# A change to a kernel

A Trainium2 kernel in Tile. Each change is traced through the code before it is run; then its result is given, and at the end why.

## The inputs

From the reference program:

~~~python
D_MODEL = 2048
BATCH = 1
SEQ = 256
DEPTH = 1
CHUNK = 64
D_MIX = D_MODEL
NORM_EPS = 1e-6
DSA_WIDTH = D_MIX // 2
DSA_HEAD_DIM = 128
DSA_HEADS = DSA_WIDTH // DSA_HEAD_DIM
IDX_HEADS = 16
IDX_DIM = 64
TOPK_MAX = 256
ROPE_THETA = 10000.0
RWKV_WIDTH = D_MIX - DSA_WIDTH
RWKV_HEAD_DIM = 64
RWKV_HEADS = RWKV_WIDTH // RWKV_HEAD_DIM
DECAY_LORA = 64
AICL_LORA = 64
GATE_LORA = 160
GN_EPS = 64e-5
N_GROUPS = 4
EXPERTS_PER_GROUP = 4
N_EXPERTS = N_GROUPS * EXPERTS_PER_GROUP
TOP_K_IN_GROUP = 2
D_EXPERT = 512
DSA_SPLITS = (DSA_WIDTH, DSA_WIDTH, DSA_WIDTH, IDX_HEADS * IDX_DIM, IDX_DIM, IDX_HEADS)
RWKV_SPLITS = (RWKV_WIDTH, DECAY_LORA, RWKV_WIDTH, RWKV_WIDTH, AICL_LORA, GATE_LORA)
DSA_COLS = sum(DSA_SPLITS)
RWKV_COLS = sum(RWKV_SPLITS)
IN_COLS = DSA_COLS + RWKV_COLS
DEPTH_2 = 2
HEAD_DIM = 128
EPS = 1e-6
DN_QK_HEADS = 8
DN_V_HEADS = 16
DN_DK = 128
DN_DV = 128
DN_CONV = 4
DN_CHUNK = 64
SW_HEADS = 8
SW_PATTERNS = ((128, 1), (512, 4), (2048, 16))
def setup_inputs(seed=0):
    out = dict(first_inputs(seed))
    for name, value in second_inputs(seed + 1).items():
        if name != "x":
            out[name + "_2"] = value
    return out
def setup_inputs(seed=0):
    import zlib
    import numpy as np
    out = dict(_drawn_inputs(seed))
    spreads = {}
    factors = {'q_gain': 4.986,
     'k_gain': 6.255,
     'k_k': 21.787,
     'ln_x_w': 12.994,
     'ln_x_b': 27.634,
     'b_route_group': 8.0,
     'b_route_expert': 23.059,
     'g_ffn': 4.313,
     'dn_norm_w_2': 23.272,
     'norm_w_2': 2.985}
    for name, (base, spread) in spreads.items():
        noise = np.random.default_rng([zlib.crc32(name.encode()), seed]).standard_normal(out[name].shape)
        drawn = base * np.exp(spread * noise) if base else spread * noise
        out[name] = __import__('jax').numpy.asarray(drawn.astype(out[name].dtype))
    for name, factor in factors.items():
        out[name] = (out[name] * factor).astype(out[name].dtype)
    return out
~~~

## The kernel

This version passes the check below. Parts that the changes do not touch are left out, as marked.

~~~python
import itertools
import math
from contextlib import ExitStack
import numpy as np
import concourse.bass as bass
import concourse.tile as tile
from concourse import mybir
F = mybir.dt.float32
R = mybir.dt.float32r
I32 = mybir.dt.int32
U8 = mybir.dt.uint8
BF = mybir.dt.bfloat16
AF = mybir.ActivationFunctionType
OP = mybir.AluOpType
AX = mybir.AxisListType.X
S = 256
D = 2048
KD = D // 128
MAGIC = float(0x5F3759DF)
# ... lines 20 to 37 left out
for _name, _w in (("g_mix", 16), ("g_ffn", 16), ("norm0", 16), ("norm1", 16), ("mu", 27), ("w0", 8),
# ... lines 39 to 63 left out
class Net:
    def __init__(self, ctx, tc, A):
# ... lines 66 to 69 left out
        self.hp = E(tc.tile_pool(name="hp", bufs=2))
# ... lines 71 to 79 left out
        self.jobs, self.ticking, self.every = [], False, 4
    def acc(self):
        return self.pa.tile([128, 512], F, name="acc", tag="acc")
# ... lines 83 to 113 left out
    def rsqrt(self, z, shape, tag, pool=None, bufs=None):
        nc = self.nc
        p, n = shape
# ... lines 117 to 123 left out
        for _ in range(3):
# ... lines 125 to 129 left out
    def transpose(self, out, in_):
        p = in_.shape[0]
# ... lines 132 to 140 left out
    def tick(self):
        if self.jobs and not self.ticking:
            self.ticking = True
            try:
                next(self.jobs[0])
            except StopIteration:
                self.jobs.pop(0)
            self.ticking = False
    @staticmethod
    def wait(n):
        for _ in range(n):
            yield
    def finish(self):
        while self.jobs:
            self.tick()
    def fetch(self, pool, src):
        w = pool.tile([128, 1024], F, name="w")
        self.nc.sync.dma_start(w[:, :src.shape[1]], src)
        return w
    def weights(self, src):
        nc = self.nc
        n = src.shape[1]
        wp, sp = next(self.ring)
        w = self.ahead.pop(0) if self.ahead else self.fetch(wp, src)
        wh = sp.tile([128, 1024], R, name="wh")
        wl = sp.tile([128, 1024], R, name="wl")
        self.split(wh[:, :n], wl[:, :n], w[:, :n])
        return wh, wl
    def project_ws(self, src, m=128, before=None):
        nc = self.nc
        ps = self.acc()[:m, :256]
        per = min(KD, 1024 // m)
        for k in range(KD):
# ... lines 174 to 180 left out
            hh, hl = self.hT(k)
            nc.tensor.matmul(ps, wh[:, s], hh, start=(k == 0), stop=False)
            nc.tensor.matmul(ps, wh[:, s], hl, start=False, stop=False)
            nc.tensor.matmul(ps, wl[:, s], hh, start=False, stop=(k == KD - 1))
        return ps
    def project_ts(self, src, pairs, lhs, before=None):
        nc = self.nc
        out = [self.acc(), self.acc()]
        for i in range(pairs):
# ... lines 190 to 192 left out
            for kk in range(2):
# ... lines 194 to 196 left out
                hh, hl = lhs(k)
                for t in range(2):
                    ts = slice(t * 128, t * 128 + 128)
                    nc.tensor.matmul(out[t], hh[:, ts], wh[:, s], start=(k == 0), stop=False)
                    nc.tensor.matmul(out[t], hh[:, ts], wl[:, s], start=False, stop=False)
                    nc.tensor.matmul(out[t], hl[:, ts], wh[:, s], start=False, stop=(k == 2 * pairs - 1))
        return out
    def project_h(self, w, before=None):
        return self.project_ts(lambda i: w[i // 2, :, i % 2 * 1024:i % 2 * 1024 + 1024], KD // 2, self.hT,
# ... lines 206 to 210 left out
    def new_hT(self):
        hh = [self.hp.tile([128, 8, S], R, name="hh") for _ in range(2)]
        hl = [self.hp.tile([128, 8, S], R, name="hl") for _ in range(2)]
        self.hT_tiles = (hh, hl)
    def hT(self, k):
        hh, hl = self.hT_tiles
        return hh[k // 8][:, k % 8], hl[k // 8][:, k % 8]
    def start_norm(self):
        self.ssq = self.sm.tile([128, 2, 4], F, name="ssq")
    def norm_chunk(self, j, gain):
# ... lines 221 to 225 left out
        if gain is None:
            return
        for kk in range(0, 4, 2):
# ... lines 229 to 233 left out
            for i in range(2):
                k = 4 * j + kk + i
                hh, hl = self.hT(k)
                self.split(hh, hl, pt[:, i], scale=self.col(gain, k))
# ... lines 238 to 252 left out
    def from_x(self, gain):
        self.new_hT()
        self.start_norm()
        if gain == "g_ffn":
            self.route_weights(self.sm, ("kf", "vf"))
        for j in range(4):
            self.norm_chunk(j, gain)
            if gain == "g_ffn":
                self.route_chunk(j)
        self.end_norm()
    def add_out(self, w, first, tiles, gain=None, last=False, parts=range(4)):
        nc = self.nc
        lhs = lambda k: (tiles[k // 2][0][:, k % 2], tiles[k // 2][1][:, k % 2])
        for j in parts:
            src = lambda i: w[j, (first + i) // 2, :, (first + i) % 2 * 1024:(first + i) % 2 * 1024 + 1024]
            out = self.project_ts(src, len(tiles), lhs)
# ... lines 269 to 271 left out
            if last:
                self.norm_chunk(j, gain)
                if gain == "g_ffn":
                    self.route_chunk(j)
    def tri_consts(self, pool):
        self.blkr = pool.tile([128, 128], R, name="blkr", bufs=1)
        self.nc.scalar.activation(self.blkr, self.c("blk16"), AF.Copy)
    def tri_blocks(self, a4, pool):
# ... lines 280 to 286 left out
        parts = pool.tile([128, 2, 64], R, name="tcp", bufs=1)
        self.split(parts[:, 0], parts[:, 1], cc.rearrange("p a b -> p (a b)"))
        rows = pool.tile([128, 2, 2, 8, 64], R, name="trows", bufs=1)
# ... lines 290 to 359 left out
        hp = bank4()
# ... lines 361 to 377 left out
    def pipeline(self, n, every, first, project, front, tri, back, between):
# ... lines 379 to 382 left out
        for s in range(n + 2):
            gens = []
            if s >= 2:
                gens.append(back(s - 2, fronts.pop(s - 2), inverses.pop(s - 2)))
            if 1 <= s <= n:
                gens.append(run(tri, inverses, s - 1, fronts[s - 1]))
            if s < n:
                gens.append(run(front, fronts, s, *given.pop(s)))
            self.jobs.append(self.threads(*gens))
# ... lines 392 to 394 left out
            self.finish()
# ... lines 396 to 417 left out
    def rwkv_buffers(self):
        nc, rp = self.nc, self.rp
        zero = lambda n, shape: (rp.tile([128] + shape, F, name=n, bufs=1))
# ... lines 421 to 436 left out
    def rwkv_lora(self):
# ... lines 438 to 442 left out
        for n in ("dg", "last"):
# ... lines 444 to 446 left out
            self.sg.append(d)
    def rwkv_project(self, p):
        return [self.shifted((kind, p), self.rj.tile([128, S], F, name=f"{kind}f", bufs=2)) for kind in ("k", "v", "r")]
    def rwkv_front(self, p, kf, vf, rf):
        nc, rp = self.nc, self.rp
        tmp = lambda n, shape=(128, S), **k: rp.tile(list(shape), F, name=n, **k)
# ... lines 453 to 455 left out
        sq = work("sq")
        nc.scalar.activation(sq, kf, AF.Square, scale=self.col("k_k", p))
# ... lines 458 to 547 left out
    def rwkv_back(self, p, front, inverse):
# ... lines 549 to 551 left out
        tmp = lambda n, shape=(128, S), **k: rp.tile(list(shape), F, name=n, **k)
        G, st = self.G[p % 3], self.st[p % 2]
        _, kr, vk, bon, ds = front
# ... lines 555 to 600 left out
        sq = tmp("ysq", tag="yw").rearrange("p (a b) -> p a b", a=4)
# ... lines 602 to 624 left out
    def y_pair(self, pool):
        yh = pool.tile([128, 2, S], R, name="yh", bufs=self.y_bufs)
        yl = pool.tile([128, 2, S], R, name="yl", bufs=self.y_bufs)
        self.y_tiles.append((yh, yl))
        return yh, yl
    def rope(self, dst, src, cos, sin, half, pool, tag):
        nc = self.nc
        n = src.shape[1]
# ... lines 633 to 676 left out
    def dsa_queries(self, j, out):
# ... lines 678 to 680 left out
        for t in range(2):
# ... lines 682 to 684 left out
            parts.append(qr)
# ... lines 686 to 695 left out
    def dsa_index(self):
        nc, dp = self.nc, self.dp
        self.sel = dp.tile([128, 2, S], F, name="sel")
        for t in range(2):
# ... lines 700 to 720 left out
            for _ in range(8):
                nc.vector.max(m8, sc[:, :n])
                nc.vector.match_replace(sc[:, :n], m8, sc[:, :n], TAKEN)
            nc.vector.tensor_scalar(self.sel[:, t, :n], sc[:, :n], 0.9 * TAKEN, NEG, op0=OP.is_gt, op1=OP.mult)
# ... lines 725 to 728 left out
    def dsa_heads(self, i, out, res):
        nc, dp = self.nc, self.dp
        m = dp.tile([128, 8], F, name="qm", bufs=2)
        q, qr = ([dp.tile([128, 4, 128], F, name=n, tag="w2", bufs=6) for _ in range(2)] for n in ("qa", "qb"))
# ... lines 733 to 756 left out
    def softmax(self, lg, pool):
        nc = self.nc
        heads = lg.shape[1]
# ... lines 760 to 768 left out
    def dsa_attend(self, j, qT, kT):
        nc, dp = self.nc, self.dp
        for h in range(0, 4, 2):
            po = self.bank().rearrange("p (a b) -> p a b", a=2)
            for t in range(2):
# ... lines 774 to 779 left out
                nc.vector.scalar_tensor_tensor(lg[:, :, :n], bank[:, :, :n], 128 ** -0.5,
                                               self.sel[:, t:t + 1, :n].to_broadcast([128, 2, n]),
# ... lines 782 to 803 left out
    def layer_mix(self):
        nc, A, pool = self.nc, self.A, self.tc.tile_pool
# ... lines 806 to 828 left out
        with pool(name="yp", bufs=6) as self.yp, pool(name="rj", bufs=1) as self.rj:
            self.rwkv_consts()
            with pool(name="dp", bufs=1) as self.dp:
# ... lines 832 to 834 left out
                self.qiT = [w4("qiT") for _ in range(2)]
                self.jobs += [self.dsa_keys(self.last), self.dsa_queries(0, queries)]
                self.jobs.append(self.dsa_queries(1, self.project_h(A["w_dsa"][1])))
                self.dsa_consts()
                self.jobs.append(self.dsa_index())
                self.vt = dp.tile([128, 2, 1024], F, name="vt")
                for j in range(2):
                    qk = [w4("qT"), w4("kT")]
                    for i in range(2):
                        self.jobs.append(self.dsa_heads(i, self.project_h(A["w_dsa"][4 + 2 * j + i]), qk[i]))
                    self.dsa_values(j)
                    self.jobs.append(self.dsa_attend(j, *qk))
                self.rwkv_lora()
                first = self.rwkv_project(0)
                self.finish()
# ... lines 850 to 866 left out
    def route_weights(self, pool, tags):
        wr = next(self.ring)[0].tile([128, 1024], F, name="w")
        self.nc.sync.dma_start(wr[:, :KD * 20], self.A["w_route"])
        self.wr = []
        for i in range(2):
            wh, wl = (pool.tile([128, S], R, name=f"wr{t}", tag=t, bufs=2)[:, :160] for t in tags)
            self.split(wh, wl, wr[:, 160 * i:160 * i + 160])
            self.wr.append((wh, wl))
        self.logits = self.sm.tile([128, S], F, name="rbc", bufs=1)[:20]
    def route_chunk(self, j):
        nc = self.nc
        wh, wl = self.wr[j // 2]
        ps = self.bank()[:20, :S]
        for k in range(4 * j, 4 * j + 4):
            s = slice(20 * (k % 8), 20 * (k % 8) + 20)
            hh, hl = self.hT(k)
            nc.tensor.matmul(ps, wh[:, s], hh, start=(k == 4 * j), stop=False)
            nc.tensor.matmul(ps, wl[:, s], hh, start=False, stop=False)
            nc.tensor.matmul(ps, wh[:, s], hl, start=False, stop=(k == 4 * j + 3))
        if j == 0:
            nc.scalar.activation(self.logits, ps, AF.Copy)
        else:
            nc.vector.tensor_tensor(out=self.logits, in0=ps, in1=self.logits, op=OP.add)
    def first_max(self, e, mx, out):
        nc, t_ = self.nc, self.route_tile
        bc4 = lambda a: a.to_broadcast([128, 2, 4])
        m, o = t_(out + "_m", (128, 2, 1)), t_(out, (128, 2, 4))
        nc.vector.tensor_tensor(out=o, in0=e, in1=bc4(mx), op=OP.is_equal)
        nc.vector.tensor_tensor(out=o, in0=o, in1=bc4(self.c("wgt4")[:, None, :]), op=OP.mult)
        nc.vector.tensor_reduce(out=m, in_=o, axis=AX, op=OP.max)
        nc.vector.tensor_tensor(out=o, in0=o, in1=bc4(m), op=OP.is_equal)
        return o
    def route_tile(self, name, shape, dt=F):
        return self.mp.tile(list(shape), dt, name=name, bufs=1)
    def reduced(self, x, op, out):
        m = self.route_tile(out, (128, 2, 1))
        self.nc.vector.tensor_reduce(out=m, in_=x, axis=AX, op=op)
        return m
    def route(self):
        nc, t_ = self.nc, self.route_tile
        lt = self.logits
        strict, ones = t_("strictr", (128, 128), R), t_("onesr", (128, 128), R)
        nc.scalar.activation(strict, self.c("strict"), AF.Copy)
        nc.scalar.activation(ones, self.c("ones"), AF.Copy)
        self.lg = t_("rlg", (128, 2, 20))
        bank = self.bank()
        for t in range(2):
            self.transpose(bank[:, 20 * t:20 * t + 20], lt[:, 128 * t:128 * t + 128])
        for t in range(2):
            nc.vector.scalar_tensor_tensor(self.lg[:, t], bank[:, 20 * t:20 * t + 20], self.rstd[:, t:t + 1],
                                           self.row("b_route"), op0=OP.mult, op1=OP.add)
        lg = self.lg[:, :, 0:4]
        self.lgm = self.reduced(lg, OP.max, "lgm")
        self.oh = self.first_max(lg, self.lgm, "oh")
        ohr = t_("ohr", (128, 8), R)
        nc.vector.tensor_copy(ohr, self.oh.rearrange("p a b -> p (a b)"))
        bank = self.bank()
        nc.tensor.matmul(bank[:, 0:8], ones, ohr, start=True, stop=True)
        nc.tensor.matmul(bank[:, 8:16], strict, ohr, start=True, stop=True)
        count = t_("count", (128, 8))
        nc.vector.tensor_copy(count, bank[:, 0:8])
        pl = t_("pl", (128, 2, 4))
        nc.vector.tensor_tensor(out=pl[:, 0], in0=bank[:, 8:12], in1=self.oh[:, 0], op=OP.mult)
        nc.vector.tensor_tensor(out=pl[:, 1], in0=bank[:, 12:16], in1=count[:, 0:4], op=OP.add)
        nc.vector.tensor_tensor(out=pl[:, 1], in0=pl[:, 1], in1=self.oh[:, 1], op=OP.mult)
        self.rank = self.reduced(pl, OP.add, "rank")
        big = t_("big", (128, 1))
        nc.vector.tensor_tensor(out=count[:, 0:4], in0=count[:, 0:4], in1=count[:, 4:8], op=OP.add)
        nc.vector.tensor_reduce(out=big, in_=count[:, 0:4], axis=AX, op=OP.max)
        self.full = t_("full", (128, 1), I32)
        nc.vector.tensor_scalar(self.full, big, 128.5, None, op0=OP.is_gt)
        self.rc = t_("rc", (128, 2, 4, 6))
    def combine(self):
        nc, t_ = self.nc, self.route_tile
        bc4 = lambda a: a.to_broadcast([128, 2, 4])
        def exps(l, m, out):
            e = t_(out, (128, 2, 4))
            nc.vector.tensor_tensor(out=e, in0=l, in1=bc4(m), op=OP.subtract)
            nc.scalar.activation(e, e, AF.Exp)
            return e
        den = self.reduced(exps(self.lg[:, :, 0:4], self.lgm, "eg"), OP.add, "den")
        le4 = t_("le4", (128, 2, 4, 4))
        nc.vector.tensor_tensor(out=le4, in0=self.lg[:, :, 4:].rearrange("p t (g e) -> p t e g", g=4),
                                in1=self.oh[:, :, None, :].to_broadcast([128, 2, 4, 4]), op=OP.mult)
        le = t_("le", (128, 2, 4))
        nc.vector.tensor_reduce(out=le, in_=le4, axis=AX, op=OP.add)
        ee = exps(le, self.reduced(le, OP.max, "lem"), "ee")
        o1 = self.first_max(ee, self.reduced(ee, OP.max, "eem"), "o1")
        e2 = t_("e2", (128, 2, 4))
        nc.vector.scalar_tensor_tensor(e2, o1, -2.0, ee, op0=OP.mult, op1=OP.add)
        m2 = self.reduced(e2, OP.max, "m2")
        o2 = self.first_max(e2, m2, "o2")
        nc.vector.scalar_tensor_tensor(den, m2, 1.0, den, op0=OP.add, op1=OP.mult)
        nc.vector.reciprocal(den, den)
        nc.vector.tensor_tensor(out=o2, in0=o2, in1=bc4(m2), op=OP.mult)
        nc.vector.tensor_tensor(out=o1, in0=o1, in1=o2, op=OP.add)
        nc.vector.tensor_tensor(out=o1, in0=o1, in1=bc4(den), op=OP.mult)
        shape = [128, 2, 4, 4]
        nc.vector.tensor_tensor(out=self.rc[:, :, :, 0:4], in0=o1[:, :, None, :].to_broadcast(shape),
# ... lines 966 to 972 stand in the diff
            nc.vector.tensor_scalar(sel[:, t], self.c("iota"), rank[:, t], self.oh[:, t, g:g + 1],
                                    op0=OP.is_equal, op1=OP.mult)
        gh = self.gp.tile([128, KD, 128], R, name="gh", tag="hh")
        gl = self.gp.tile([128, KD, 128], R, name="gl", tag="hl")
        for k in range(0, KD, 4):
            bank = self.bank().rearrange("p (a b) -> p a b", a=4)
            for i in range(4):
                for t in range(2):
                    nc.tensor.matmul(bank[:, i], self.x[:, t, 128 * (k + i):128 * (k + i) + 128], sel[:, t],
# ... lines 982 to 987 stand in the diff
        for t in range(2):
            self.transpose(bank[:, 128 + 128 * t:256 + 128 * t], sel[:, t])
        rg = mp.tile([128, 6], F, name="rg")
        nc.vector.tensor_copy(rg, bank[:, 0:6])
        selT = mp.tile([128, 2, 128], R, name="selT")
        nc.scalar.activation(selT, bank[:, 128:384].rearrange("p (a b) -> p a b", a=2), AF.Copy)
        rh = mp.tile([128, 1], F, name="rh")
        nc.vector.tensor_scalar(rh, rg[:, 4:5], 0.5, None, op0=OP.mult)
        cw = mp.tile([128, 4], F, name="cw")
        nc.vector.tensor_scalar(cw, rg[:, 0:4], rg[:, 4:5], rh, op0=OP.mult, op1=OP.mult)
        return gh, gl, selT, rh, cw
    def expert_weights(self, name, x, i):
        return self.A[name][x, i // 2, :, i % 2 * 1024:i % 2 * 1024 + 1024]
    def expert_up(self, g, e, gathered):
        nc, mp, A = self.nc, self.mp, self.A
        gh, gl, _, rh, cw = gathered
        x = 4 * g + e
        gu = []
        for n in ("w_e_gate", "w_e_up"):
            ps = self.bank()
            for k in range(KD):
                if k % 2 == 0:
                    wh, wl = self.weights(self.expert_weights(n, x, k // 2))
                    self.tick()
                s = slice(k % 2 * 512, k % 2 * 512 + 512)
                nc.tensor.matmul(ps, gh[:, k], wh[:, s], start=(k == 0), stop=False)
                nc.tensor.matmul(ps, gh[:, k], wl[:, s], start=False, stop=False)
                nc.tensor.matmul(ps, gl[:, k], wh[:, s], start=False, stop=(k == KD - 1))
            gu.append(ps)
        he = mp.tile([128, 512], F, name="he")
        nc.scalar.activation(he, gu[0], AF.Tanh, scale=rh)
        nc.vector.scalar_tensor_tensor(he, he, 1.0, gu[0], op0=OP.add, op1=OP.mult)
        nc.vector.scalar_tensor_tensor(he, gu[1], cw[:, e:e + 1], he, op0=OP.mult, op1=OP.mult)
        hh = mp.tile([128, 512], R, name="heh")
        hl = mp.tile([128, 512], R, name="hel")
        self.jobs.insert(0, self.expert_turn(he, hh, hl))
        return hh, hl
    def expert_turn(self, he, hh, hl):
        yield
        bank = self.bank()
        for i in range(4):
            self.transpose(bank[:, 128 * i:128 * i + 128], he[:, 128 * i:128 * i + 128])
        yield
        self.split(hh, hl, bank)
    def expert_down(self, g, e, he, down):
        nc, A = self.nc, self.A
        hh, hl = he
        x = 4 * g + e
        for j in range(4):
            for k in range(4):
                if k % 2 == 0:
                    wh, wl = self.weights(A["w_e_down"][x, j, :, k * 512:k * 512 + 1024])
                    self.tick()
                s = slice(k % 2 * 512, k % 2 * 512 + 512)
                ks = slice(128 * k, 128 * k + 128)
                first, last = e == 0 and k == 0, e == 3 and k == 3
# ... lines 1044 to 1056 stand in the diff
            down = [self.acc() for _ in range(4)]
            now = gathered
            for e in range(4):
                if e < 3:
                    after = self.expert_up(g, e + 1, now)
                elif g < 3:
                    after = self.expert_up(g + 1, 0, gathered)
# ... lines 1064 to 1076 stand in the diff
            dh = mp.tile([128, 512], R, name="dh")
            dl = mp.tile([128, 512], R, name="dl")
            self.split(dh, dl, down[j])
            yield
            for t in range(2):
                bank = self.bank()
                nc.tensor.matmul(bank, selT[:, t], dh, start=True, stop=False)
                nc.tensor.matmul(bank, selT[:, t], dl, start=False, stop=True)
                xs = self.x[:, t, 512 * j:512 * j + 512]
                nc.vector.tensor_tensor(out=xs, in0=bank, in1=xs, op=OP.add)
            yield
            if gain:
                self.norm_chunk(j, gain)
    def expect_experts(self):
        self.wq_pool = self.tc.tile_pool(name="wq", bufs=13, side="right")
        self.wq = self.wq_pool.__enter__()
        self.first = [self.fetch(self.wq, self.expert_weights("w_e_gate" if i < 8 else "w_e_up", 0, i % 8))
                      for i in range(13)]
    def layer_moe(self):
        nc, tc, A = self.nc, self.tc, self.A
        ring, self.gp = self.ring, self.hp
        with tc.tile_pool(name="mp", bufs=2) as self.mp, tc.tile_pool(name="sq", bufs=1) as sq, tc.tile_pool(name="wr", bufs=6) as wr:
            wq, ahead = self.wq, self.first
# ... lines 1100 to 1114 stand in the diff
    def delta_consts(self):
        nc, dj, A = self.nc, self.dj, self.A
        t_ = lambda n, shape: dj.tile(list(shape), F, name=n, bufs=1)
        self.tri_consts(dj)
        ps = self.project_ws(A["w_ab"], 32)
        ab = t_("ab", (32, S))
        nc.vector.tensor_tensor(out=ab, in0=ps, in1=self.rbc[:32], op=OP.mult)
        bank = self.bank()
        for t in range(2):
            self.transpose(bank[:, 32 * t:32 * t + 32], ab[:, 128 * t:128 * t + 128])
        bank = bank[:, :64].rearrange("p (a b) -> p a b", a=2)
        row = lambda n: self.row(n)[:, None, :].to_broadcast([128, 2, 16])
        self.beta = t_("beta", (128, 2, 16))
        nc.scalar.activation(self.beta, bank[:, :, 0:16], AF.Tanh, scale=0.5)
        nc.vector.tensor_scalar(self.beta, self.beta, 0.5, 0.5, op0=OP.mult, op1=OP.add)
        self.hbeta = t_("hbeta", (128, 2, 16))
        nc.vector.tensor_scalar(self.hbeta, self.beta, 0.5, None, op0=OP.mult)
        z, e = t_("az", (128, 2, 16)), t_("ae", (128, 2, 16))
        nc.vector.tensor_tensor(out=z, in0=bank[:, :, 16:32], in1=row("dt_bias"), op=OP.add)
        nc.vector.tensor_scalar(e, z, -1.0, None, op0=OP.mult)
        nc.vector.tensor_tensor(out=e, in0=e, in1=z, op=OP.min)
        nc.scalar.activation(e, e, AF.Exp)
        nc.scalar.activation(e, e, AF.Ln, bias=1.0)
        nc.vector.scalar_tensor_tensor(z, z, 0.0, e, op0=OP.max, op1=OP.add)
        al = t_("al", (128, 16))
        nc.scalar.activation(al, self.row("a_log"), AF.Exp)
        nc.vector.scalar_tensor_tensor(z, z, -1.0, al[:, None, :].to_broadcast([128, 2, 16]), op0=OP.mult, op1=OP.mult)
        bank = self.bank()
        for t in range(2):
            nc.tensor.matmul(bank[:, 16 * t:16 * t + 16], self.c("incl"), z[:, t], start=True, stop=True)
            nc.tensor.matmul(bank[:, 32 + 16 * t:48 + 16 * t], self.c("ones"), z[:, t], start=True, stop=True)
        self.gc = t_("gc", (128, 2, 16))
        nc.scalar.activation(self.gc, bank[:, :32].rearrange("p (a b) -> p a b", a=2), AF.Copy)
        self.eg = t_("eg", (128, 2, 16))
        nc.scalar.activation(self.eg, self.gc, AF.Exp)
        self.nbeg = t_("nbeg", (128, 2, 16))
        nc.vector.scalar_tensor_tensor(self.nbeg, self.eg, -1.0, self.beta, op0=OP.mult, op1=OP.mult)
        self.erest = t_("erest", (128, 16))
        nc.vector.tensor_tensor(out=self.erest, in0=bank[:, 32:48], in1=self.gc[:, 0], op=OP.subtract)
        nc.scalar.activation(self.erest, self.erest, AF.Exp)
        bank = self.bank()
        two = t_("two", (128, 2, 2, 32))
        nc.gpsimd.memset(two, 0.0)
        for i in range(2):
            nc.vector.tensor_copy(two[:, :, i, 0:16], self.gc)
        for t in range(2):
            self.transpose(bank[:64, 128 * t:128 * t + 128], two[:, t].rearrange("p a b -> p (a b)"))
        self.gcT = dj.tile([64, S], R, name="gcT", bufs=1)
        nc.scalar.activation(self.gcT, bank[:64, :S], AF.Copy)
        nc.vector.tensor_tensor(out=self.gcT[32:], in0=bank[32:64, :S], in1=self.gcT[32:].bitcast(F), op=OP.subtract)
        self.pick = dj.tile([64, 32], R, name="pick", bufs=1)
        for i in range(2):
            nc.scalar.activation(self.pick[32 * i:32 * i + 32], self.c("id32")[32 * i:32 * i + 32], AF.Copy)
        self.hdn = t_("hdn", (128, 1))
        nc.vector.tensor_scalar(self.hdn, self.col("dn_norm"), 0.5, None, op0=OP.mult)
    def conv_silu(self, key, col, out):
        nc = self.nc
        ps = self.project_ws(self.A["w_hyb"][HYB_POS[key]])
        pad = self.dj.tile([128, S + 3], F, name="cpad", tag="work", bufs=5)
        nc.gpsimd.memset(pad[:, 0:3], 0.0)
        nc.vector.tensor_tensor(out=pad[:, 3:], in0=ps, in1=self.rbc, op=OP.mult)
        w = lambda j: self.col("dn_conv", 4 * col + j)
        y = self.dj.tile([128, S], F, name="cy", tag="work", bufs=5)
        nc.scalar.activation(y, pad[:, 0:S], AF.Copy, scale=w(0))
        for j in range(1, 4):
            nc.vector.scalar_tensor_tensor(y, pad[:, j:j + S], w(j), y, op0=OP.mult, op1=OP.add)
        th = self.dj.tile([128, S], F, name="cth", tag="work", bufs=5)
        nc.scalar.activation(th, y, AF.Tanh, scale=0.5)
        nc.vector.scalar_tensor_tensor(out, th, 1.0, y, op0=OP.add, op1=OP.mult)
    def silu2(self, key, out):
        nc = self.nc
        ps = self.project_ws(self.A["w_hyb"][HYB_POS[key]])
        z = self.dj.tile([128, S], F, name="zz", tag="work", bufs=5)
        nc.vector.tensor_tensor(out=z, in0=ps, in1=self.rbc, op=OP.mult)
        nc.scalar.activation(out, z, AF.Tanh, scale=0.5)
        nc.vector.scalar_tensor_tensor(out, out, 1.0, z, op0=OP.add, op1=OP.mult)
    def delta_project(self, p):
        dj = self.dj
        qk = dj.tile([128, 2, S], F, name="qk", bufs=4)
        v = dj.tile([128, 2, S], F, name="dv", bufs=2)
# ... lines 1195 to 1199 left out
    def delta_front(self, p, qk, v):
        nc, dn = self.nc, self.dn
        tmp = lambda n, shape, **k: dn.tile(list(shape), F, name=n, **k)
# ... lines 1203 to 1269 left out
    def delta_back(self, p, front, inverse):
        nc, dn = self.nc, self.dn
        tmp = lambda n, shape, **k: dn.tile(list(shape), F, name=n, **k)
        _, q, k, qs, kt, a4, qd, vb = front
# ... lines 1274 to 1310 left out
        sq = tmp("osq", (128, 4, 128), tag="oy", bufs=1)
# ... lines 1312 to 1317 left out
        for _ in range(2):
# ... lines 1319 to 1334 left out
    def sw_rope(self, q, t):
        r = self.rts[:, t]
        n = q.shape[1]
# ... lines 1338 to 1340 left out
    def sw_heads(self, out, res):
        nc, sw = self.nc, self.sw
        parts = []
        for t in range(2):
            q = sw.tile([128, 4, 128], F, name="sq", bufs=2)
            parts.append(q)
# ... lines 1347 to 1406 left out
    def layer_hybrid(self):
        nc, A, pool = self.nc, self.A, self.tc.tile_pool
# ... lines 1409 to 1411 left out
        with pool(name="yp", bufs=6) as self.yp, pool(name="dj", bufs=1) as self.dj:
            with pool(name="sw", bufs=2) as self.sw:
# ... lines 1414 to 1417 left out
                def heads(chunk, name):
                    res = self.sw.tile([128, 4, S], F, name=name, bufs=2)
                    self.jobs.append(self.sw_heads(self.project_h(A["w_sw"][chunk]), res))
# ... lines 1421 to 1424 left out
                for c in range(6):
                    res = heads(4 + c, "sqT")
                    qs += [res[:, i] for i in range(4)]
                    while 3 * done + 3 <= len(qs):
                        bz = self.sw.tile([128, S], F, name="bz", bufs=3)
                        self.silu2(("bz", done), bz)
                        self.jobs.append(self.sw_attend(done, qs[3 * done:3 * done + 3], kTs[done // 4][:, done % 4], bz))
# ... lines 1432 to 1434 left out
                self.finish()
# ... lines 1436 to 1453 left out
    def layer_conv(self):
        nc, A, pool = self.nc, self.A, self.tc.tile_pool
# ... lines 1456 to 1505 left out
def _ws(w, cols, m=128):
    k = w.shape[0] // 128
    out = np.empty((len(cols), 128, k, m), np.float32)
    v = w.reshape(k, 128, w.shape[1])
    for i, runs in enumerate(cols):
        at = 0
# ... lines 1512 to 1516 left out
def _ts(w, starts, n=512):
    k = w.shape[0] // 512
    v = w.reshape(k, 4, 128, w.shape[1])
# ... lines 1520 to 1522 left out
        at = 0
# ... lines 1524 to 1529 left out
def layouts(I):
# ... lines 1531 to 1533 left out
    o["xT"] = x.T.reshape(KD, 128, S).transpose(1, 0, 2)
# ... lines 1535 to 1539 left out
    for t in MIX_TILES:
# ... lines 1541 to 1548 left out
        runs.append(r)
        m = np.zeros(128, np.float32)
        at = 0
# ... lines 1552 to 1555 left out
        mus.append(m)
    k = w.reshape(KD, 128, -1)
    o["w_mix"] = _ws(w, [[(c, n) for c, n in r if c is not None] for r in runs])
    i = MIX_POS["last"]
    last = np.zeros((128, KD, 128), np.float32)
# ... lines 1561 to 1572 left out
    wr = np.concatenate([I["w_route_group"][0], I["w_route_expert"][0]], 1)
    o["w_route"] = wr.reshape(KD, 128, 20).transpose(1, 0, 2).reshape(128, KD * 20)
# ... lines 1575 to 1595 left out
    put("norm0", _feat(I["norm_w_2"][0]))
# ... lines 1597 to 1652 left out
def kernel(**inputs):
# ... lines 1654 to 1657 left out
    A = {n: nc.dram_tensor(n, a.shape, mybir.dt.from_np(a.dtype), kind="ExternalInput").ap()
         for n, a in arrays.items()}
    A["out"] = nc.dram_tensor("out", (128, 2, D), F, kind="ExternalOutput").ap()
# ... lines 1661 to 1664 left out
~~~

## The check

Each version is built for the chip and then run in the instruction-level simulator with its race detector on. The run must end, and the outputs must be finite and agree with the reference within bounds. A version can fail by a data race, a semaphore race, a deadlock, NaN or inf, wrong values, a read of memory that it has not written, or a refusal by the build. The simulator fills memory that was never written with NaN and refuses most reads of bytes that still belong to an earlier tile. Tile gives a tile its slot at its first write; tiles of one tag take their slots in the order in which the code first writes them, while other ready work may be reordered; a deadlock over slots is found when the kernel is built.

## Change 1, to the kernel above

~~~diff
--- before.py
+++ after.py
@@ -966,7 +966,7 @@
                                 in1=self.oh[:, :, :, None].to_broadcast(shape), op=OP.mult)
         for t in range(2):
             nc.vector.tensor_copy(self.rc[:, t, :, 4:6], self.rstd[:, t:t + 1, None].to_broadcast([128, 4, 2]))
-    def gather(self, g, rank):
+    def gather(self, g, rank, scales=None):
         nc, mp = self.nc, self.mp
         sel = mp.tile([128, 2, 128], F, name="sel_g")
         for t in range(2):
@@ -982,6 +982,8 @@
                                      start=(t == 0), stop=(t == 1))
             for i in range(4):
                 self.split(gh[:, k + i], gl[:, k + i], bank[:, i], scale=self.col("g_ffn", k + i))
+        if scales:
+            scales()
         bank = self.bank()
         for t in range(2):
             nc.tensor.matmul(bank[:, 0:6], sel[:, t], self.rc[:, t, g], start=(t == 0), stop=(t == 1))
@@ -1044,13 +1046,7 @@
                 nc.tensor.matmul(down[j], hh[:, ks], wh[:, s], start=first, stop=False)
                 nc.tensor.matmul(down[j], hh[:, ks], wl[:, s], start=False, stop=False)
                 nc.tensor.matmul(down[j], hl[:, ks], wh[:, s], start=False, stop=last)
-    def experts(self, base, gain):
-        nc, mp = self.nc, self.mp
-        rank = self.rank
-        if base:
-            rank = mp.tile([128, 2, 1], F, name="rank_b", bufs=1)
-            nc.vector.tensor_scalar(rank, self.rank, -float(base), None, op0=OP.add)
-        gathered = self.gather(0, rank)
+    def experts(self, gathered, gain):
         he = self.expert_up(0, 0, gathered)
         self.finish()
         for g in range(4):
@@ -1064,13 +1060,25 @@
                 self.expert_down(g, e, he, down)
                 he = after
                 if e == 1 and g < 3:
-                    gathered = self.gather(g + 1, rank)
+                    gathered = self.gather(g + 1, self.rank)
             self.finish()
-            if g == 3 and not base:
+            if g == 3:
                 self.new_hT()
                 self.start_norm()
             self.jobs.append(self.back(now[2], down, gain if g == 3 else None))
         self.finish()
+    def more_experts(self):
+        rank = self.mp.tile([128, 2, 1], F, name="rank_b", bufs=1)
+        self.nc.vector.tensor_scalar(rank, self.rank, -128.0, None, op0=OP.add)
+        for g in range(4):
+            gathered = self.gather(g, rank)
+            down = [self.acc() for _ in range(4)]
+            for e in range(4):
+                he = self.expert_up(g, e, gathered)
+                self.finish()
+                self.expert_down(g, e, he, down)
+            self.jobs.append(self.back(gathered[2], down, None))
+            self.finish()
     def back(self, selT, down, gain):
         nc, mp = self.nc, self.mp
         for j in range(4):
@@ -1100,15 +1108,14 @@
             ahead += [self.fetch(wr, self.expert_weights("w_e_up", 0, i)) for i in range(5, min(5+6,8))]
             ahead += [self.fetch(wr, self.expert_weights("w_e_gate", 1, i)) for i in range(6-3)]
             self.route()
+            gathered = self.gather(0, self.rank, self.combine)
             full = nc.values_load(self.full[0:1, 0:1], min_val=0, max_val=1,
                                   skip_runtime_bounds_check_because="a comparison gives 0 or 1")
             with tc.If(full > 0):
-                self.combine()
-                self.experts(128, None)
-            self.combine()
+                self.more_experts()
             self.ring = zip(itertools.cycle([wq] * 13 + [wr] * 6 + [self.wp] * 3), itertools.cycle([sq] * 1 + [self.sp] * 3))
             self.ahead = ahead
-            self.experts(0, "norm0")
+            self.experts(gathered, "norm0")
         self.wq_pool.__exit__(None, None, None)
         self.ring = ring
         self.end_norm()
~~~

### Trace

1. The hunks in order.
 - `gather` gains `scales=None`.
 - `gather` calls `scales()` after the x gather and before `bank = self.bank()` for the `self.rc` matmul.
 - `experts` takes a ready `gathered` and loses `base` and `rank_b`.
 - The gather for group g+1 uses `self.rank`, and the `new_hT` condition becomes `g == 3`. It touches tags hh and hl of `hp`, bufs=2.
 - New `more_experts` touches `rank_b`, four gathers, acc tiles, he, heh, hel, dh, dl and `self.x`.
 - `layer_moe` calls `gather(0, self.rank, self.combine)` before `values_load` and the `If`, and drops both separate `combine()` calls.

2. `scales`: is `self.rc` complete before its first read? `route` creates `self.rc` as (128, 2, 4, 6), with no write there. `combine` writes `[:, :, :, 0:4]` by one tensor_tensor, then 4:6 for t = 0 and t = 1 by `tensor_copy(self.rc[:, t, :, 4:6], ...)`. Together these cover all six columns for both t and all four g. The first reader is `nc.tensor.matmul(bank[:, 0:6], sel[:, t], self.rc[:, t, g], ...)`, which follows `scales()` in the code. Tile draws the read-after-write edge. All later gathers pass no `scales` and read the same bytes, with no second writer.

3. Are the inputs of `combine` ready? It reads `self.lg`, `self.lgm`, `self.oh` and `self.rstd`. `route`, called just before, writes the first three and itself reads `self.rstd`. Its temporaries have bufs=1 and are each written by one call. Beside `self.rc`, `combine` changes only its own temporaries, such as den, o1, o2 and the e tiles. `self.oh`, which `gather` reads as a scalar before and after, is only an operand. Operand memory: the lg, oh and rc tiles are all in SBUF, with no PSUM operand and no GpSimd work. This place closes.

4. PSUM around the callback: is a bank left half used while `scales()` runs? The gather loop handles four k at a time. It fills one bank by start at t=0 and stop at t=1 for each i, then splits it. Trips k = 0, 4, 8, 12 all finish before the callback. The new `self.bank()` is taken after it, and `combine` takes no bank. The Trainium skill says the chip clears has_written bits over a whole bank and quadrant for a starting matmul; each i's pair here is finished before the next i starts, so no open group loses its bits.

5. Slots of hh and hl across the `If`. gh is [128, 16, 128] fp32r, 8 KiB per partition, the same as [128, 8, 256]; bufs=2. The two hT halves are last read by `route_chunk`, which feeds `route`, so both slots free before the gathers need them.
 - Gather(0) before the `If` takes slot A, held until `expert_up(0, 3, now)` after the `If`.
 - In `more_experts`, g=0 takes slot B.
 - g=1 needs a slot: does it need A, which is freed only after the `If`? That would be a deadlock.

 Slots are allocated from the free pool, and a tile's release depends on its accessors. The gh of g=0 is last read by `expert_up(0, 3, gathered)`, inside the loop and before g=1's first write in code order. So B returns, and g=1, 2 and 3 each get B in turn. The loop never starts group g+1 before group g is finished, so one slot suffices.

6. The same question for `mp`, bufs=2: sel_g, rg, selT, rh, cw. The outer gather keeps selT, rh and cw alive across the `If`, one slot each. sel_g and rg are done when gather ends. In `more_experts`, rh and cw end at `expert_up(g, 3)`. selT ends in `back`, and `self.finish()` drains `back` before the next gather. At most two of each are live. The middle trip g=2 finds the slot of g=1 free.

7. Expert order in `more_experts`. `expert_up` inserts `expert_turn` at the front of the jobs, and the following `finish()` runs its transposes and the split into hh and hl. Only then does `expert_down` read them. One he/heh/hel set is live at a time. For e=0..3, `first` holds at e=0, k=0 and `last` at e=3, k=3, so each down[j] is one group across 16 contraction steps. No other acc tile is written until `back` has read these.

8. `back` with None: `if gain:` is false, so no `norm_chunk` runs and no ssq is needed. In the expert code `new_hT` and `start_norm` now sit only in `experts` at g == 3, which runs once. At that point all gh tiles have had their last read, since `expert_up(3, 3)` precedes and `finish()` ends the jobs. Two hh and two hl slots are available.

9. Values: does moving gather(0) ahead of the `If` read other x than before? `back` in the `If` adds to `self.x`. Its selT selects rank - 128 equal to iota, so only tokens with rank of at least 128 in their group get non-zero additions. The main gathers select rank 0 to 127. `oh` is one-hot over groups, so a token has one group and one rank. The rows gathered first and the rows changed are disjoint, and later main gathers also read unchanged rows. rstd is the old norm's in both places. The write of x in the `If` after the read in gather(0) is a WAR that Tile tracks.

10. Weights: `self.ring` is replaced and `self.ahead` set only after the `If`, as `self.ahead = ahead` shows. Inside, 16 experts draw 16 + 8 pairs each, 384 in all, the same count as the deleted `experts(128, None)`. The fetched wq and wr tiles stay untouched for `experts(gathered, "norm0")`, whose first call is still `expert_up(0, 0, ...)`, the order in which they were fetched. Earlier ring setup is in lines left out and is not altered.

11. `values_load(self.full...)`: full is written by `route` and nothing in gather or `combine` writes it. If the branch is not taken, gathered(0), rc and selT were written outside it, so later reads are of written bytes. This removes the dependence on a second `combine`. No new tile name or size appears, `rank_b` included, so space hardly grows.

12. Weighing: the riskiest access is g=1's gh in the `If` while gathered(0) holds a slot. It closes by the release after `expert_up(g, 3, gathered)` and the free-pool allocation. The next is `rc`, closed by `scales()` standing before its matmul. No fault follows from the printed lines, and the forecast is that the version passes. A residual doubt remains on slots held across the `If`.

Verdict before the run: it passes the check (chance of passing: 86 in 100).

### Result

The version deadlocked.

~~~text
DeadlockException: Deadlock detected!
Tile wh_12724 (needed by I-12726, InstActivation from kernel.py::136) is waiting for a slot of tag 'wh' (without tag= or offset=, a tile's tag is its name) of pool 'sq' (bufs=1); all of that tag's slots are held by wh_12684.
Tile w_12941 (needed by I-12942, InstDMACopy from kernel.py::158) is waiting for a slot of tag 'w' (without tag= or offset=, a tile's tag is its name) of pool 'wq' (bufs=13); all of that tag's slots are held by w_12929, w_7046, w_7048, w_7050, w_7052, w_7054, w_7056, w_7058, w_7060, w_7062, w_7064, w_7066, w_7068.
Tile w_13099 (needed by I-13100, InstDMACopy from kernel.py::158) is waiting for a slot of tag 'w' (without tag= or offset=, a tile's tag is its name) of pool 'wr' (bufs=6); all of that tag's slots are held by w_7098, w_7100, w_7102, w_7104, w_7106, w_7108.
Tile gh_7286 (needed by I-7280, BassTileConditionalBlock from kernel.py::1114) is waiting for a slot of tag 'hh' of pool 'hp' (bufs=2); only 1 of that tag's slots is held (by gh_7150), but this control-flow block can't start until as many are free as its body uses.
If the tiles on a line above must be live at the same time, raise bufs= for their tag or give some of them another tag.
  line 1668, in kernel: with tile.TileContext(nc) as tc, ExitStack() as ctx:
~~~

## Trying a fix

The message says that the `If` (kernel.py::1114) cannot start: tag hh of `hp` has 2 slots, gh_7150 holds one, and the block must find free as many as its body uses. gh_7150 comes from `gather(0, self.rank, self.combine)`, moved before the `If` by the change and read after it by `expert_up`. The body writes four gh in turn and is charged both slots. Step 5 wrongly closed this by letting one slot return. The wh, wq and wr lines are likely later work queued behind the block. Tag hl repeats the slip, and so do selT, rh and cw in `mp` (bufs=2), which step 6 dismissed. The repair can make the body use one slot of each. Reusing one set adds no space.

~~~diff
--- before.py
+++ after.py
@@ -967,5 +967,12 @@
         for t in range(2):
             nc.vector.tensor_copy(self.rc[:, t, :, 4:6], self.rstd[:, t:t + 1, None].to_broadcast([128, 4, 2]))
-    def gather(self, g, rank, scales=None):
+    def gather_tiles(self):
+        gh = self.gp.tile([128, KD, 128], R, name="gh", tag="hh")
+        gl = self.gp.tile([128, KD, 128], R, name="gl", tag="hl")
+        selT = self.mp.tile([128, 2, 128], R, name="selT")
+        rh = self.mp.tile([128, 1], F, name="rh")
+        cw = self.mp.tile([128, 4], F, name="cw")
+        return gh, gl, selT, rh, cw
+    def gather(self, g, rank, scales=None, kept=None):
         nc, mp = self.nc, self.mp
         sel = mp.tile([128, 2, 128], F, name="sel_g")
@@ -973,6 +980,5 @@
             nc.vector.tensor_scalar(sel[:, t], self.c("iota"), rank[:, t], self.oh[:, t, g:g + 1],
                                     op0=OP.is_equal, op1=OP.mult)
-        gh = self.gp.tile([128, KD, 128], R, name="gh", tag="hh")
-        gl = self.gp.tile([128, KD, 128], R, name="gl", tag="hl")
+        gh, gl, selT, rh, cw = kept or self.gather_tiles()
         for k in range(0, KD, 4):
             bank = self.bank().rearrange("p (a b) -> p a b", a=4)
@@ -992,9 +998,6 @@
         rg = mp.tile([128, 6], F, name="rg")
         nc.vector.tensor_copy(rg, bank[:, 0:6])
-        selT = mp.tile([128, 2, 128], R, name="selT")
         nc.scalar.activation(selT, bank[:, 128:384].rearrange("p (a b) -> p a b", a=2), AF.Copy)
-        rh = mp.tile([128, 1], F, name="rh")
         nc.vector.tensor_scalar(rh, rg[:, 4:5], 0.5, None, op0=OP.mult)
-        cw = mp.tile([128, 4], F, name="cw")
         nc.vector.tensor_scalar(cw, rg[:, 0:4], rg[:, 4:5], rh, op0=OP.mult, op1=OP.mult)
         return gh, gl, selT, rh, cw
@@ -1071,6 +1074,7 @@
         rank = self.mp.tile([128, 2, 1], F, name="rank_b", bufs=1)
         self.nc.vector.tensor_scalar(rank, self.rank, -128.0, None, op0=OP.add)
+        kept = self.gather_tiles()
         for g in range(4):
-            gathered = self.gather(g, rank)
+            gathered = self.gather(g, rank, kept=kept)
             down = [self.acc() for _ in range(4)]
             for e in range(4):
~~~

The body now has one gh, gl, selT, rh and cw for all four groups, so one free slot of each tag suffices beside the set held by the first gather. The rewrites become tracked write-after-read waits: `expert_up` and `back` of a group are issued before the next gather. No tag grows. A left-out tile that lives across the `If` could still block it, but sel_g and rg end with the first gather, so passing is likely. Chance of passing: 88 in 100.

The patched version passed the check.

The run confirms that with one kept set of gathered tiles the block can start; the patched version was not run on a chip. The patch cures the fault. Inside the `If`, a group's writes to the kept tiles wait for the last reads of those bytes by the group before; the gather before the `If` stays. No run tested the sharing of selT, rh and cw alone, so its need is not proven. The message names the holders of the wh and w slots. The patch changes neither tag and the version passes, which fits those lines being consequences of the blocked `If`.

## Why change 1 failed

The rule comes from the message: a control-flow block "can't start until as many are free as its body uses". A slot held across the block by a tile whose last reader has to wait for the block can never be among the free ones. Where the body's new tiles use more slots of that tag than the held tiles leave, the block waits for a release that waits for the block.

Before the change no gather stood before the `If`: `self.experts(128, None)` gathered inside it and the main gather came after it, so no gathered tile lived across it.

On a chip. The build stops while the instructions are being ordered, so no program exists and nothing reaches a chip.

The trace in hindsight. Step 5 asked the right question, whether g=1 would need slot A, and closed it with "B returns, and g=1, 2 and 3 each get B in turn" and "one slot suffices". It assumed that slots are handed out trip by trip inside the `If`, as liveness allows. An `If` is scheduled as one unit, and the slots that its body takes for its new tiles have to be free at its start. The code showed two slots of `tag="hh"`, four new tiles in the body and one tile held across it by `gathered`.

Step 6 repeats the assumption: "At most two of each are live" counts the outer tile, so selT, rh and cw each left one free slot for a body that makes four tiles. The patched version shares these too, so whether their tags would also block it is not shown.

Step 12 named the right access and then closed it by the same free-pool argument. Step 10's total of 384 weight pairs recounts correctly.

To carry over. When a change makes a tile live across a Tile `If`, compare the slots of its tag left free at the block's start with the slots the body's new tiles use (up to bufs for a tag it allocates repeatedly), since liveness inside the body does not reduce that need.
